# A change to a kernel

A Trainium2 kernel in Tile. Each change is traced through the code before it is run; then its result is given, and at the end why.

## The inputs

From the reference program:

~~~python
D_MODEL = 1024
BATCH = 1
SEQ = 512
DEPTH = 2
N_A_LAYERS = DEPTH // 2
N_B_LAYERS = DEPTH - N_A_LAYERS
M_EXPAND = 2
M_D_INNER = M_EXPAND * D_MODEL
M_HEADDIM = 64
M_HEADS = M_D_INNER // M_HEADDIM
M_GROUPS = 4
M_D_STATE = 128
M_D_CONV = 4
M_CHUNK = 128
M_CONV_DIM = M_D_INNER + 2 * M_GROUPS * M_D_STATE
M_IN_DIM = 2 * M_D_INNER + 2 * M_GROUPS * M_D_STATE + M_HEADS
SB_HEAD_DIM = 64
SB_HEADS = D_MODEL // SB_HEAD_DIM
SB_WIDTH = SB_HEADS * SB_HEAD_DIM
SB_BLOCK = 128
EPS = 1e-6
DEPTH_2 = 1
CHUNK = 64
PLE_DIM = 256
A_HEADS = 4
A_DK = 128
A_DV = 128
A_WIDTH = A_HEADS * A_DV
B_HEADS = 8
B_HD = 64
B_WIDTH = B_HEADS * B_HD
B_LEFT_CHUNKS = 8
B_BAND = (B_LEFT_CHUNKS + 1) * CHUNK
MAX_REL = 128
N_REL = 2 * MAX_REL + 1
D_FF = ((8 * D_MODEL // 3 + 255) // 256) * 256
IN_SIZES = (A_HEADS * A_DK, A_HEADS * A_DK, A_WIDTH, A_WIDTH,
            B_WIDTH, B_WIDTH, B_WIDTH,
            D_MODEL, D_MODEL)
D_IN = sum(IN_SIZES)
_drawn_inputs = setup_inputs
def setup_inputs(seed=0):
    out = dict(first_inputs(seed))
    for name, value in second_inputs(seed + 1).items():
        if name != "x":
            out[name + "_2"] = value
    return out
def setup_inputs(seed=0):
    import zlib
    import numpy as np
    out = dict(_drawn_inputs(seed))
    spreads = {}
    factors = {'ada_b': 4.221,
     'm_conv_b': 8.0,
     'm_d': 2.723,
     'm_norm_g': 3.727,
     'kv_ada_b': 8.0,
     'kv_norm_g': 7.299,
     'norm_mix_g_2': 7.525,
     'hgrn_onorm_g_2': 8.0,
     'attn_qnorm_g_2': 8.0,
     'attn_knorm_g_2': 8.0,
     'attn_rel_bias_2': 6.792,
     'norm_ffn_g_2': 7.11,
     'norm_ple_g_2': 64.0,
     'p_2': 3.873,
     'w_ple_gate_2': 5.779,
     'w_ple_proj_2': 3.864}
    for name, (base, spread) in spreads.items():
        noise = np.random.default_rng([zlib.crc32(name.encode()), seed]).standard_normal(out[name].shape)
        drawn = base * np.exp(spread * noise) if base else spread * noise
        out[name] = __import__('jax').numpy.asarray(drawn.astype(out[name].dtype))
    for name, factor in factors.items():
        out[name] = (out[name] * factor).astype(out[name].dtype)
    return out
~~~

## The kernel

This version passes the check below.

~~~python
from contextlib import ExitStack
import numpy as np
import concourse.bass as bass
import concourse.tile as tile
from concourse import mybir
from concourse._compat import with_exitstack
from concourse.masks import make_identity
F32 = mybir.dt.float32
F32R = mybir.dt.float32r
BF16 = mybir.dt.bfloat16
AF = mybir.ActivationFunctionType
ALU = mybir.AluOpType
AX = mybir.AxisListType
PSUM = bass.MemoryType.PSUM
DRAM = bass.MemoryType.DRAM
P = 128
T = 512
NT = T // P
D = 1024
KD = D // P
EPS = 1e-6
NEG = -1.0e30
PAR = [
    ("c", 8), ("norm_g", 16), ("ada_b", 48), ("kv_ada_b", 16), ("kv_norm_g", 8),
    ("m_conv_b", 24), ("m_conv_w", 96), ("m_norm_g", 16), ("final_g", 8),
    ("norm_mix_g_2", 8), ("hgrn_lb_logits_2", 4), ("hgrn_onorm_g_2", 1),
    ("norm_ffn_g_2", 8), ("norm_ple_g_2", 8), ("m_d", 16), ("qn", 1), ("kn", 1),
]
PCOL = {}
_c = 0
for _n, _w in PAR:
    PCOL[_n] = _c
    _c += _w
NPAR = _c
@with_exitstack
def tile_kernel(ctx: ExitStack, tc: tile.TileContext, a: dict, taps: dict = None):
    nc = tc.nc
    taps = taps or {}
    cnt = [0]
    def maker(pool):
        def mk(shape, dt=F32, tag=None, bufs=None):
            cnt[0] += 1
            kw = {} if bufs is None else {"bufs": bufs}
            return pool.tile(list(shape), dt, tag=tag, name=f"{tag}_{cnt[0]}", **kw)
        return mk
    con = maker(ctx.enter_context(tc.tile_pool(name="con", bufs=1)))
    wpl = maker(ctx.enter_context(tc.tile_pool(name="wpl", bufs=2)))
    slot = maker(ctx.enter_context(tc.tile_pool(name="slot", bufs=NSLOT)))
    sm = maker(ctx.enter_context(tc.tile_pool(name="sm", bufs=2)))
    psm = maker(ctx.enter_context(tc.tile_pool(name="psm", bufs=4, space=PSUM)))
    psx = maker(ctx.enter_context(tc.tile_pool(name="psx", bufs=4, space=PSUM)))
    phase = ExitStack()
    ypl = maker(phase.enter_context(tc.tile_pool(name="ypl", bufs=2)))
    dr = maker(ctx.enter_context(tc.tile_pool(name="dr", bufs=1, space=DRAM)))
    V, A_, G, TE = nc.vector, nc.scalar, nc.gpsimd, nc.tensor
    def S(dt=F32):
        return slot([P, T], dt, tag="s")
    def MM():
        return psm([P, T], F32, tag="mm")
    def PX():
        return psx([P, T], F32, tag="px")
    def tap(name, tiles):
        if name in taps:
            for j, t in enumerate(tiles):
                nc.sync.dma_start(taps[name][j * P:(j + 1) * P, :], t)
    ident = con([P, P], F32, "ident")
    make_identity(nc, ident)
    ones = con([P, P], F32, "ones")
    G.memset(ones, 1.0)
    mhalf = con([P, 8], F32, "mhalf")
    G.memset(mhalf, -0.5)
    up = con([P, P], F32, "up")
    G.memset(up, 1.0)
    G.affine_select(out=up, in_=up, pattern=[[1, P]], compare_op=ALU.is_ge, fill=0.0,
                    base=0, channel_multiplier=-1)
    identb = con([P, P], BF16, "identb")
    V.tensor_copy(identb, ident)
    negm = con([P, P], BF16, "negm")
    G.memset(negm, 0.0)
    G.affine_select(out=negm, in_=negm, pattern=[[-1, P]], compare_op=ALU.is_gt, fill=NEG,
                    base=0, channel_multiplier=1)
    par = con([P, NPAR], F32, "par")
    nc.sync.dma_start(par, a["par"])
    def pc(name, j=0, n=1):
        return par[:, PCOL[name] + j:PCOL[name] + j + n]
    pri, last_mm = [0], [None]
    loaded, ready = {}, {}
    def preload(name, nb, kb):
        raw = wpl([P, 1024], F32, tag="raw")
        nc.sync.dma_start(raw, a[name][nb, kb])
        loaded[name, nb, kb] = raw
    def split_panel(name, nb, kb):
        with ExitStack() as st:
            if (name, nb, kb) in ready:
                return ready[name, nb, kb]
            if pri[0]:
                st.enter_context(tc.high_priority(offset=pri[0]))
            if (name, nb, kb) not in loaded:
                preload(name, nb, kb)
            raw = loaded[name, nb, kb]
            hi = wpl([P, 1024], F32R, tag="hi")
            lo = wpl([P, 1024], F32R, tag="lo")
            A_.copy(hi, raw)
            V.tensor_tensor(lo, raw, hi.bitcast(F32), ALU.subtract)
        return hi, lo
    def mm3(out, wh, wl, xh, xl, start, stop):
        TE.matmul(out, wh, xh, start=start, stop=False)
        TE.matmul(out, wh, xl, start=False, stop=False)
        last_mm[0] = TE.matmul(out, wl, xh, start=False, stop=stop).ins
    def fm(name, blocks, xs, consume, group=1, kbs=None):
        w, kt, nw = (a[name], *PANEL.get(name, (4, 256)))
        kbs = range(w.shape[1]) if kbs is None else kbs
        blocks = list(blocks)
        sets = [blocks[:group]] + [[b] for b in blocks[group:]]
        per = nw // P
        for st in sets:
            ps = None
            for kb in kbs:
                pan = [split_panel(name, nb, kb) for nb in st]
                if ps is None:
                    ps = [[MM() for _ in range(per)] for _ in st]
                if len(st) > 1:
                    order = [(k, i, n) for k in range(kt) for i in range(len(st)) for n in range(per)]
                else:
                    order = [(k, 0, n) for n in range(per) for k in range(kt)]
                for k, i, n in order:
                    kk = (kb - kbs[0]) * kt + k
                    o = k * nw + n * P
                    hi, lo = pan[i]
                    last = kb == kbs[-1] and k == kt - 1
                    mm3(ps[i][n], hi[:, o:o + P], lo[:, o:o + P], xs[kk][0], xs[kk][1], kk == 0, last)
                    if last:
                        consume(st[i] * per + n, ps[i][n])
                        yield
    def go(*gens):
        for g in gens:
            for _ in g:
                pass
    def step(gen, n=1):
        for _ in range(n):
            next(gen, None)
    def mix(a_, b_, na, nb):
        live = [a_, b_]
        while live:
            for g, n in ((a_, na), (b_, nb)):
                if g in live:
                    for _ in range(n):
                        try:
                            next(g)
                        except StopIteration:
                            live.remove(g)
                            break
    def tm(name, nb, xs, consume):
        w = a[name]
        KB = w.shape[1]
        ps = None
        for kb in range(KB):
            hi, lo = split_panel(name, nb, kb)
            if ps is None:
                ps = [MM() for _ in range(NT)]
            for t in range(NT):
                for k in range(2):
                    kk = kb * 2 + k
                    sl = slice(t * P, (t + 1) * P)
                    wh, wl = hi[:, k * T:(k + 1) * T], lo[:, k * T:(k + 1) * T]
                    xh, xl = xs[kk]
                    TE.matmul(ps[t], xh[:, sl], wh, start=kk == 0, stop=False)
                    TE.matmul(ps[t], xh[:, sl], wl, start=False, stop=False)
                    TE.matmul(ps[t], xl[:, sl], wh, start=False, stop=kk == 2 * KB - 1)
                if kb == KB - 1:
                    consume(t, ps[t])
            yield
    def split(x):
        hi, lo = S(F32R), S(F32R)
        A_.copy(hi, x)
        V.tensor_tensor(lo, x, hi.bitcast(F32), ALU.subtract)
        return hi, lo
    def split_scaled(x, col):
        hi, lo = S(F32R), S(F32R)
        A_.activation(hi, x, AF.Copy, scale=col)
        V.scalar_tensor_tensor(lo, x, col, hi.bitcast(F32), ALU.mult, ALU.subtract)
        return hi, lo
    def rsqrt_cols(ssq, n, width, pre=None):
        v = sm([P, 64], F32, tag="st_v")[:, :width]
        if pre is None:
            V.tensor_scalar(v, ssq, 1.0 / n, EPS, ALU.mult, ALU.add)
        else:
            V.tensor_tensor(v, ssq, pre, ALU.mult)
            V.tensor_scalar(v, v, 1.0 / n, EPS, ALU.mult, ALU.add)
        r = sm([P, 64], F32, tag="st_r")[:, :width]
        t = sm([P, 64], F32, tag="st_t")[:, :width]
        if width <= 8:
            G.tensor_tensor(r, v, mhalf[:, :width], ALU.pow)
        else:
            A_.activation(t, v, AF.Sqrt)
            V.reciprocal(r, t)
        V.tensor_tensor(t, r, r, ALU.mult)
        V.scalar_tensor_tensor(t, t, -0.5, v, ALU.mult, ALU.mult)
        V.scalar_tensor_tensor(r, t, 1.5, r, ALU.add, ALU.mult)
        return r
    def col_sums(ps_cols, acc):
        for t in range(NT):
            TE.matmul(ps_cols[:, t:t + 1], acc[:, t * P:(t + 1) * P], ones[:, 0:1],
                      start=True, stop=True)
    def row_cols(ps):
        row = S()
        A_.copy(row[0:1], ps[0:1])
        ps = PX()
        for t in range(NT):
            TE.transpose(ps[:, t:t + 1], row[0:1, t * P:(t + 1) * P], ident[0:1, 0:1])
        return ps
    def rows(r):
        dg = S()
        for t in range(NT):
            V.tensor_scalar(dg[:, t * P:(t + 1) * P], ident, r[:, t:t + 1], None, ALU.mult)
        ps = PX()
        TE.matmul(ps, ones, dg, start=True, stop=True)
        return ps
    def sq_more(acc, x, scale=1.0):
        s = S()
        A_.activation(s, x, AF.Square, scale=scale)
        if acc is None:
            return s
        V.tensor_tensor(acc, acc, s, ALU.add)
        return acc
    def rms_rows(acc):
        pst = PX()
        col_sums(pst, acc)
        r = rsqrt_cols(pst[:, 0:NT], D, NT)
        return rows(r)
    def rms_sb(acc):
        ps = rms_rows(acc)
        rb = S()
        V.tensor_copy(rb, ps)
        return rb
    ct = con([P, KD], F32, "ct")
    cth = con([P, KD], F32, "cth")
    A_.activation(cth, pc("c", 0, 8), AF.Tanh, scale=0.5)
    V.tensor_scalar(cth, cth, 0.5, 0.5, ALU.mult, ALU.add)
    V.tensor_tensor(ct, cth, pc("c", 0, 8), ALU.mult)
    ada = con([P, 64], F32, "ada")
    def ada_panel(nb, kb):
        raw = wpl([P, 1024], F32, tag="araw")
        nc.sync.dma_start(raw, a["w_ada"][nb, kb])
        return raw
    def ada_bias(nb):
        j = nb * 4
        if j < 24:
            return pc("ada_b", j, 4)
        if j < 40:
            return pc("kv_ada_b", j - 24, 4)
        return pc("ada_b", 24 + j - 40, 4)
    def ada_sum(nb, ws, npe=0):
        acc = S()
        ps = PX()
        nv = KD - npe
        for kk in range(nv):
            if kk == 0:
                V.tensor_scalar(acc, ws(kk), ct[:, 0:1], None, ALU.mult)
            else:
                V.scalar_tensor_tensor(acc, ws(kk), ct[:, kk:kk + 1], acc, ALU.mult, ALU.add)
            if kk % 2 == 1:
                yield
        if npe:
            for kk in range(nv, KD):
                TE.matmul(ps[0:1], ct[:, kk:kk + 1], ws(kk), start=kk == nv, stop=False)
            TE.matmul(ps[0:1], ones[:, 0:1], acc, start=False, stop=True)
            yield
            ps = row_cols(ps)
        else:
            col_sums(ps, acc)
        V.tensor_tensor(ada[:, nb * 4:nb * 4 + 4], ps[:, 0:4], ada_bias(nb), ALU.add)
        yield
    def ada_blocks(*nbs):
        for nb in nbs:
            raws = {}
            def ws(kk):
                if kk % 2 == 0:
                    raws[0] = ada_panel(nb, kk // 2)
                return raws[0][:, kk % 2 * T:kk % 2 * T + T]
            yield from ada_sum(nb, ws)
    xT = []
    for k in range(KD):
        t = S()
        nc.sync.dma_start(t, a["xT"][k * P:(k + 1) * P, :])
        xT.append(t)
    first = {}
    for nb in range(4):
        first[nb] = []
        for kk in range(KD):
            t = S()
            nc.sync.dma_start(t, a["w_ada"][nb, kk // 2, :, kk % 2 * T:kk % 2 * T + T])
            first[nb].append(t)
        if nb == 0:
            preload("w_xbc", 2, 0)
            preload("w_xbc", 0, 0)
    NH = 32
    na = con([P, NH], F32, "na")
    G.dma_start(na, a["a_log"].to_broadcast([P, NH]))
    h = []
    g0 = con([P, KD], F32, "g0")
    with tc.manual_schedule():
        ps = PX()
        for k in range(KD):
            sq = S()
            A_.activation(sq, xT[k], AF.Square)
            TE.matmul(ps[0:1], ones[:, 0:1], sq, start=k == 0, stop=k == KD - 1)
        sums = [ada_sum(nb, lambda kk, nb=nb: first[nb][kk], 4) for nb in range(4)]
        step(sums[0], 2)
        cols = row_cols(ps)
        step(sums[0])
        rb = rows(rsqrt_cols(cols[:, 0:NT], D, NT))
        ts = [S() for _ in range(KD)]
        for nb in range(4):
            if nb < 3:
                step(sums[nb + 1], 2)
            for k in (2 * nb, 2 * nb + 1):
                V.tensor_tensor(ts[k], xT[k], rb, ALU.mult)
            go(sums[nb])
            for k in (2 * nb, 2 * nb + 1):
                V.scalar_tensor_tensor(g0[:, k:k + 1], ada[:, 2 * k:2 * k + 1], 1.0,
                                       pc("norm_g", k), ALU.add, ALU.mult)
            for k in (2 * nb, 2 * nb + 1):
                t = ts[k]
                A_.activation(t, t, AF.Identity, scale=g0[:, k:k + 1],
                              bias=ada[:, 2 * k + 1:2 * k + 2])
                h.append(split(t))
                if nb == 0:
                    key = ("w_xbc", 2 - 2 * k, 0)
                    ready[key] = split_panel(*key)
            if nb < 3:
                step(sums[nb + 1])
            if nb == 1:
                A_.activation(na, na, AF.Exp)
    def gain(name, j0, scale0, tag):
        t = con([P, KD], F32, tag)
        for i in (0, 4):
            V.scalar_tensor_tensor(t[:, i:i + 4], ada[:, scale0 + i:scale0 + i + 4], 1.0,
                                   pc(name, j0 + i, 4), ALU.add, ALU.mult)
        return t
    rbx = S()[:8]
    G.dma_start(rbx[:, 0:257], a["rel"])
    rbc = con([8, 1], F32, "rbc")
    V.tensor_copy(rbc, rbx[:, 256:257])
    V.tensor_scalar(rbx[:, 0:257], rbx[:, 0:257], rbc, None, ALU.subtract)
    V.memset(rbx[:, 257:], 0.0)
    rbd = dr([8, T], F32, tag="rbd")
    G.dma_start(rbd, rbx)
    hv = rbd.rearrange("h w -> (h w)")
    cw = con([P, 96], F32, "cw")
    V.tensor_scalar(cw, pc("m_conv_w", 0, 96), 0.5, None, ALU.mult)
    cb = con([P, 24], F32, "cb")
    V.tensor_scalar(cb, pc("m_conv_b", 0, 24), 0.5, None, ALU.mult)
    hp = con([NH, 1], F32, "hp")
    G.dma_start(hp, a["dt_bias"])
    acd = dr([NH, T], F32, tag="acd")
    acT = con([P, NT, NH], F32, "acT")
    ldT = con([P, NT, NH], F32, "ldT")
    def mamba_dt():
        dtp = MM()
        hi, lo = split_panel("w_dt", 0, 0)
        for k in range(KD):
            mm3(dtp, hi[:, k * P:(k + 1) * P], lo[:, k * P:(k + 1) * P], h[k][0], h[k][1],
                k == 0, k == KD - 1)
        zf = S()[:NH]
        V.tensor_scalar(zf, dtp[:NH], hp, None, ALU.add)
        pz = PX()
        for c in range(NT):
            TE.transpose(pz[:, c * NH:(c + 1) * NH], zf[:, c * P:(c + 1) * P], ident[:NH, :NH])
        w = [S() for _ in range(2)]
        z, u, q1, sx, s2, dt_ = [w[i // 4][:, i % 4 * P:i % 4 * P + P] for i in range(6)]
        V.tensor_copy(z, pz[:, 0:NT * NH])
        A_.activation(u, z, AF.Abs)
        A_.activation(u, u, AF.Exp, scale=-1.0)
        V.tensor_scalar(q1, u, 2.0, None, ALU.add)
        V.reciprocal(q1, q1)
        V.tensor_tensor(sx, u, q1, ALU.mult)
        V.tensor_tensor(s2, sx, sx, ALU.mult)
        V.tensor_scalar(q1, s2, 1.0 / 15, None, ALU.mult)
        for c in (13, 11, 9, 7, 5, 3):
            V.scalar_tensor_tensor(q1, q1, 1.0 / c, s2, ALU.add, ALU.mult)
        V.scalar_tensor_tensor(q1, q1, 1.0, sx, ALU.add, ALU.mult)
        V.tensor_scalar(s2, z, 0.0, None, ALU.max)
        V.scalar_tensor_tensor(dt_, q1, 2.0, s2, ALU.mult, ALU.add)
        av = u
        V.scalar_tensor_tensor(av.rearrange("p (c h) -> p c h", c=NT), dt_.rearrange("p (c h) -> p c h", c=NT),
                               -1.0, na.unsqueeze(1).to_broadcast([P, NT, NH]), ALU.mult, ALU.mult)
        pa = PX()
        for c in range(NT):
            TE.matmul(pa[:NH, c * P:(c + 1) * P], av[:, c * NH:(c + 1) * NH], up, start=True, stop=True)
        ar = S()[:NH]
        A_.copy(ar, pa[:NH])
        G.dma_start(acd, ar)
        pb = PX()
        TE.matmul(pb[:, 0:P], up, av, start=True, stop=True)
        ld = ldT.rearrange("p c h -> p (c h)")
        V.tensor_scalar(ld, dt_, 2.0 ** -60, None, ALU.max)
        A_.activation(ld, ld, AF.Ln)
        V.tensor_tensor(ld, ld, z, ALU.min)
        V.tensor_copy(acT.rearrange("p c h -> p (c h)"), pb[:, 0:P])
    def mamba_proj(g, out):
        xsT = ypl([P, NT, T], F32, tag="xsT", bufs=2)
        Y = ypl([P, 4, T], F32, tag="Y", bufs=2)
        BT = S()
        out.update(xsT=xsT, Y=Y, BT=BT)
        def conv(j, ps):
            jj = j % 6
            ch = g * 4 + jj if jj < 4 else (16 + g if jj == 4 else 20 + g)
            u, x = S(), S()
            A_.copy(x, ps)
            A_.activation(u, x, AF.Identity, bias=cb[:, ch:ch + 1], scale=cw[:, 72 + ch:73 + ch])
            for i in (1, 2, 3):
                w = cw[:, (3 - i) * 24 + ch:(3 - i) * 24 + ch + 1]
                V.scalar_tensor_tensor(u[:, i:], x[:, :T - i], w, u[:, i:], ALU.mult, ALU.add)
            th = S()
            A_.activation(th, u, AF.Tanh)
            V.scalar_tensor_tensor(u, th, 1.0, u, ALU.add, ALU.mult)
            out[jj] = u
            if jj < 4:
                A_.activation(Y[:, jj], u, AF.Copy, scale=pc("m_d", g * 4 + jj))
            if jj < 5:
                pt = PX()
                for c in range(NT):
                    TE.transpose(pt[:, c * P:(c + 1) * P], u[:, c * P:(c + 1) * P], ident)
                if jj < 4:
                    A_.copy(xsT[:, :, jj * P:(jj + 1) * P], pt.rearrange("p (c f) -> p c f", c=NT))
                else:
                    A_.copy(BT, pt)
        yield from fm("w_xbc", [g * 3 + 2, g * 3, g * 3 + 1], h, conv, group=2 if g == 0 else 1)
    def mamba_ssd(g, pj):
        xsT, Y, BT, Bf, Cf = pj["xsT"], pj["Y"], pj["BT"], pj[4], pj[5]
        state = None
        for c in range(NT):
            cs = slice(c * P, (c + 1) * P)
            gp = PX()
            TE.matmul(gp[:, 0:P], Bf[:, cs], Cf[:, cs], start=True, stop=True)
            Gm = sm([P, P], F32, tag="Gm")
            V.tensor_tensor(Gm, gp[:, 0:P], up, ALU.mult)
            if c < 3:
                xw = S()
            Es, CEs, bcs = [], [], []
            for q in range(2):
                h0 = g * 8 + q * 4
                bc = ypl([P, 4, P], F32, tag="bc", bufs=4)
                G.dma_start(bc, acd[h0:h0 + 4, cs].unsqueeze(0).to_broadcast([P, 4, P]))
                E = S().rearrange("p (h t) -> p h t", h=4)
                for hh in range(4):
                    A_.activation(E[:, hh], bc[:, hh], AF.Relu, scale=-1.0,
                                  bias=acT[:, c, h0 + hh:h0 + hh + 1])
                for hh in range(4):
                    A_.activation(E[:, hh], E[:, hh], AF.Exp, scale=-1.0,
                                  bias=ldT[:, c, h0 + hh:h0 + hh + 1])
                V.tensor_tensor(E, E, Gm.unsqueeze(1).to_broadcast([P, 4, P]), ALU.mult)
                if c < 3:
                    we = sm([P, 4], F32, tag="we")
                    V.tensor_tensor(we, bc[:, :, P - 1], acT[:, c, h0:h0 + 4], ALU.subtract)
                    V.tensor_tensor(we, we, ldT[:, c, h0:h0 + 4], ALU.add)
                    A_.activation(we, we, AF.Exp)
                    fs = slice(q * 256, (q + 1) * 256)
                    V.tensor_tensor(xw[:, fs].rearrange("p (h d) -> p h d", h=4),
                                    xsT[:, c, fs].rearrange("p (h d) -> p h d", h=4),
                                    we.unsqueeze(2).to_broadcast([P, 4, 64]), ALU.mult)
                if c > 0:
                    A_.activation(bc, bc, AF.Exp)
                    CE = S().rearrange("p (h t) -> p h t", h=4)
                    V.tensor_tensor(CE, bc, Cf[:, cs].unsqueeze(1).to_broadcast([P, 4, P]), ALU.mult)
                    CEs.append(CE)
                Es.append(E)
                bcs.append(bc)
            py = PX()
            for j in range(4):
                for e in range(2):
                    hh = 2 * j + e
                    o = py[e * 64:(e + 1) * 64, j * P:(j + 1) * P]
                    TE.matmul(o, xsT[:, c, hh * 64:(hh + 1) * 64], Es[hh // 4][:, hh % 4],
                              start=True, stop=c == 0)
                if c > 0:
                    for e in range(2):
                        hh = 2 * j + e
                        o = py[e * 64:(e + 1) * 64, j * P:(j + 1) * P]
                        TE.matmul(o, state[:, hh * 64:(hh + 1) * 64], CEs[hh // 4][:, hh % 4],
                                  start=False, stop=True)
            V.tensor_tensor(Y[:, :, cs], Y[:, :, cs], py.rearrange("p (j t) -> p j t", j=4), ALU.add)
            if c < 3:
                pst = PX()
                TE.matmul(pst, BT[:, cs], xw, start=True, stop=True)
                ns = S()
                if c == 0:
                    A_.copy(ns, pst)
                else:
                    for q in range(2):
                        fs = slice(q * 256, (q + 1) * 256)
                        V.tensor_tensor(ns[:, fs].rearrange("p (h d) -> p h d", h=4),
                                        state[:, fs].rearrange("p (h d) -> p h d", h=4),
                                        bcs[q][:, :, P - 1:P].to_broadcast([P, 4, 64]), ALU.mult)
                    V.tensor_tensor(ns, ns, pst, ALU.add)
                state = ns
            yield
    def mamba_z(g, pj):
        def zc(j, ps):
            th = S()
            A_.activation(th, ps, AF.Tanh, scale=0.5)
            V.scalar_tensor_tensor(th, th, 1.0, ps, ALU.add, ALU.mult)
            pj["z", j % 4] = th
        yield from fm("w_z", range(g * 2, g * 2 + 2), h, zc)
    def mamba_norm(g, pj):
        Y = pj["Y"]
        yt = [Y[:, j] for j in range(4)]
        for j in range(4):
            V.scalar_tensor_tensor(yt[j], yt[j], 0.5, pj["z", j], ALU.mult, ALU.mult)
        acc = None
        for y in yt:
            acc = sq_more(acc, y)
        pst = PX()
        col_sums(pst, acc)
        r = rsqrt_cols(pst[:, 0:NT], 512, NT)
        rb = rows(r)
        pj["ym"] = []
        for j in range(4):
            V.scalar_tensor_tensor(yt[j], yt[j], pc("m_norm_g", g * 4 + j), rb, ALU.mult, ALU.mult)
            pj["ym"].append(split(yt[j]))
        tap(f"yn{g}", yt)
    def mamba_out(g, pj):
        def oc(j, ps):
            V.scalar_tensor_tensor(xT[j], ps, ada[:, 16 + j:17 + j], xT[j], ALU.mult, ALU.add)
            if g == 3:
                pj["sq"] = sq_more(pj.get("sq"), xT[j])
        yield from fm("w_mout", range(4), pj["ym"], oc, kbs=[g])
    pj = [{} for _ in range(4)]
    first = mamba_proj(0, pj[0])
    step(first, 4)
    mamba_dt()
    go(first)
    pri[0] = PRI
    for g in range(3):
        ssd = mamba_ssd(g, pj[g])
        ad = ada_blocks(*((4, 5), (6, 7), (8, 9))[g])
        nxt = mamba_proj(g + 1, pj[g + 1])
        if g > 0:
            out = mamba_out(g - 1, pj[g - 1])
        zg = mamba_z(g, pj[g])
        step(ssd)
        for i in range(6):
            step(nxt)
            if i == 2:
                step(ssd)
            step(ad)
        step(ssd)
        for i in range(4):
            if g > 0:
                step(out, 2)
            step(ad)
        go(ssd)
        go(zg, ad)
        mamba_norm(g, pj[g])
    pd = dr([D, T], F32, tag="pd")
    ph = []
    for k in range(2):
        t = S()
        nc.sync.dma_start(t, a["pT"][k * P:(k + 1) * P, :])
        ph.append(split(t))
    def ple_out(j, ps):
        s = S()
        A_.copy(s, ps)
        G.dma_start(pd[j * P:(j + 1) * P, :], s)
    ple = fm("w_ple_proj", range(2), ph, ple_out)
    ssd, zg, out = mamba_ssd(3, pj[3]), mamba_z(3, pj[3]), mamba_out(2, pj[2])
    for i in range(4):
        step(ssd)
        step(zg)
    step(out, 4)
    mamba_norm(3, pj[3])
    go(out)
    step(ple, PLE1)
    go(mamba_out(3, pj[3]))
    x1 = xT
    tap("x1", x1)
    phase.close()
    vpl = maker(ctx.enter_context(tc.tile_pool(name="vpl", bufs=8, reuse_waits="tile")))
    def VS():
        return vpl([P, T], F32, tag="vs")
    zeros = vpl([P, T], F32, tag="zeros", bufs=1)
    G.memset(zeros, 0.0)
    rst = vpl([P, T], F32, tag="rst", bufs=1)
    G.memset(rst, 1.0)
    G.memset(rst.rearrange("p (c t) -> p c t", c=NT)[:, :, 0:1], 0.0)
    def spill(tiles, tag):
        d = dr([len(tiles) * P, T], F32, tag=tag)
        for j, t in enumerate(tiles):
            G.dma_start(d[j * P:(j + 1) * P, :], t)
        return d
    def unspill(d, n):
        out = []
        for j in range(n):
            t = S()
            nc.sync.dma_start(t, d[j * P:(j + 1) * P, :])
            out.append(t)
        return out
    gk = gain("kv_norm_g", 0, 32, "gk")
    rb = rms_rows(pj[3]["sq"])
    with tc.issue_after(last_mm[0]):
        go(ple)
    hk, xr = [], []
    for k in range(KD):
        x = S()
        V.tensor_tensor(x, x1[k], rb, ALU.mult)
        xr.append(x)
        t = S()
        A_.activation(t, x, AF.Identity, scale=gk[:, k:k + 1], bias=ada[:, 24 + k:25 + k])
        hk.append(split(t))
    x1d = spill(x1, "x1d")
    vt = {}
    def vproj():
        for nb in range(2):
            def vc(t, ps, nb=nb):
                vt[t, nb] = VS()
                A_.copy(vt[t, nb], ps)
            yield from tm("w_v", nb, hk, vc)
    kf, qf, sz = {}, {}, {}
    def kc(j, ps):
        kf[j] = S()
        A_.copy(kf[j], ps)
    def qc(j, ps):
        qf[j] = S()
        A_.activation(qf[j], ps, AF.Copy, scale=0.125)
    def szc(j, ps):
        s = S()
        A_.activation(s, ps, AF.Sigmoid)
        V.tensor_tensor(s, s, ps, ALU.mult)
        sz[j] = s
    osb = []
    def sb_pair(pr):
        banks = [[(0, 3, 0)], [(1, 3, 0)], [(0, 0, 0), (0, 2, P)], [(1, 0, 0), (1, 2, P)],
                 [(0, 1, 0)], [(1, 1, 0)]]
        at = {}
        for bk in banks:
            ps = PX()
            for e, i, o in bk:
                n = (i + 1) * P
                hs_ = slice(e * 64, (e + 1) * 64)
                TE.matmul(ps[:, o:o + n], qf[pr][hs_, i * P:(i + 1) * P], kf[pr][hs_, 0:n],
                          start=True, stop=False)
                TE.matmul(ps[:, o + n - P:o + n], identb, negm, start=False, stop=True)
            w = bk[-1][2] + (bk[-1][1] + 1) * P
            sg = S()
            A_.activation(sg[:, :w], ps[:, :w], AF.Sigmoid)
            r = S()
            A_.activation(r[:, :w], ps[:, :w], AF.Sigmoid, scale=-1.0)
            for e, i, o in bk:
                n = (i + 1) * P
                seg = r[:, o:o + n]
                V.tensor_tensor_scan(seg[:, ::-1], seg[:, ::-1], zeros[:, :n], 1.0, ALU.mult, ALU.add)
            V.tensor_tensor(sg[:, :w - 1], sg[:, :w - 1], r[:, 1:w], ALU.mult)
            for e, i, o in bk:
                at[e, i] = (sg, o)
        po = PX()
        aT = {}
        for grp in ([(0, 0)], [(1, 0)], [(0, 1), (0, 3)], [(1, 1), (1, 3)], [(0, 2), (1, 2)]):
            pt = PX()
            o = 0
            s = S()
            for e, j in grp:
                aT[e, j] = (s, o)
                for i in range(j, NT):
                    src, so = at[e, i]
                    TE.transpose(pt[:, o:o + P], src[:, so + j * P:so + (j + 1) * P], ident)
                    o += P
            if grp[0][1] == 0:
                V.tensor_copy(s[:, :o], pt[:, :o])
            else:
                A_.copy(s[:, :o], pt[:, :o])
        for j in range(NT):
            n = (NT - j) * P
            for e in range(2):
                s, o = aT[e, j]
                TE.matmul(po[e * 64:(e + 1) * 64, j * P:], vt[j, pr // 4][:, pr % 4 * P + e * 64:pr % 4 * P + (e + 1) * 64],
                          s[:, o:o + n], start=j == 0, stop=j == NT - 1)
        if "osb" in taps:
            t = S()
            V.tensor_copy(t, po)
            nc.sync.dma_start(taps["osb"][pr * P:(pr + 1) * P, :], t)
        V.tensor_tensor(sz[pr], sz[pr], po, ALU.mult)
        osb.append(split(sz[pr]))
    hs = []
    def sb_in():
        yield from ada_blocks(10, 11, 12, 13)
        g1 = gain("norm_g", 8, 48, "g1")
        for k in range(KD):
            V.tensor_scalar(xr[k], xr[k], g1[:, k:k + 1], ada[:, 40 + k:41 + k], ALU.mult, ALU.add)
            hs.append(split(xr[k]))
            yield
    mix(vproj(), sb_in(), 1, 2)
    go(fm("w_k", range(4), hk, kc))
    for nb in range(4):
        go(fm("w_sbin", [nb], hs, qc))
        go(fm("w_sbin", [4 + nb], hs, lambda j, ps: szc(j - 8, ps)))
        for pr in (2 * nb, 2 * nb + 1):
            sb_pair(pr)
        if nb < 2:
            go(ada_blocks(14 + nb))
    fm_g = con([P, KD], F32, "fm_g")
    V.tensor_tensor(fm_g, pc("final_g", 0, KD), pc("norm_mix_g_2", 0, KD), ALU.mult)
    x2, hm, sq = [], [], {}
    x1 = unspill(x1d, KD)
    def x2c(j, ps):
        V.scalar_tensor_tensor(x1[j], ps, ada[:, 56 + j:57 + j], x1[j], ALU.mult, ALU.add)
        x2.append(x1[j])
        hm.append(split_scaled(x1[j], fm_g[:, j:j + 1]))
        sq[1] = sq_more(sq.get(1), x1[j])
        sq[2] = sq_more(sq.get(2), x1[j], pc("final_g", j))
    go(fm("w_sbout", range(4), osb, x2c))
    tap("x2", x2)
    pst = PX()
    col_sums(pst, sq[1])
    col_sums(pst[:, NT:], sq[2])
    r1 = rsqrt_cols(pst[:, 0:NT], D, NT)
    rr = sm([P, NT], F32, tag="rr")
    V.tensor_tensor(rr, r1, r1, ALU.mult)
    r2 = rsqrt_cols(pst[:, NT:2 * NT], D, NT, pre=rr)
    r12 = con([P, NT], F32, "r12")
    V.tensor_tensor(r12, r1, r2, ALU.mult)
    ps12 = rows(r12)
    rb12 = S()
    V.tensor_copy(rb12, ps12)
    rb1 = rows(r1)
    xf = x2
    for k in range(KD):
        V.scalar_tensor_tensor(xf[k], x2[k], pc("final_g", k), rb1, ALU.mult, ALU.mult)
    tap("xf", xf)
    xfd = spill(xf, "xfd")
    lbc = con([P, 4], F32, "lbc")
    lbe = con([P, 4], F32, "lbe")
    lbr = vpl([P, 4], F32, tag="lbr", bufs=1)
    j = PCOL["hgrn_lb_logits_2"]
    G.dma_start(lbr, a["par"][:, j:j + 4])
    V.tensor_tensor(lbe, lbr, lbr, ALU.subtract)
    A_.activation(lbe, lbe, AF.Exp)
    V.reciprocal(lbc, lbe)
    V.tensor_tensor(lbe, lbe, lbc, ALU.mult)
    V.tensor_tensor(lbe, lbe, lbe, ALU.subtract)
    lba = con([P, 4], F32, "lba")
    lbo = con([P, 4], F32, "lbo")
    lbm = con([P, 4], F32, "lbm")
    lbu = con([P, 4], F32, "lbu")
    V.tensor_scalar(lbo, lbe, -1.0, 1.0, ALU.mult, ALU.add)
    V.tensor_scalar(lbm, lbe, 0.0, None, ALU.is_gt)
    V.tensor_scalar(lbu, lbm, 0.7, None, ALU.mult)
    V.tensor_scalar(lba, lbe, 2.0 ** -60, None, ALU.max)
    A_.activation(lba, lba, AF.Ln)
    V.tensor_tensor(lba, lba, lbm, ALU.mult)
    V.tensor_scalar(lbm, lbm, 1.0, 3.0e38, ALU.subtract, ALU.mult)
    V.tensor_tensor(lba, lba, lbm, ALU.add)
    lf, qa, fu, ka = {}, {}, {}, {}
    def fc(j, ps):
        x = S()
        V.tensor_tensor(x, ps, rb12, ALU.mult)
        lf[j], fu[j], ka[j] = x, S(), S()
        A_.activation(fu[j], x, AF.Sigmoid)
        A_.activation(ka[j], x, AF.Sigmoid, scale=-1.0)
        V.tensor_scalar(fu[j], fu[j], 2.0 ** -100, None, ALU.max)
        V.tensor_scalar(x, x, lba[:, j:j + 1], lbu[:, j:j + 1], ALU.max, ALU.add)
        V.tensor_scalar(ka[j], ka[j], lbo[:, j:j + 1], None, ALU.mult)
    go(fm("w_fa", range(2), hm, fc, group=2))
    def qac(j, ps):
        qa[j] = S()
        V.scalar_tensor_tensor(qa[j], ps, float(128.0 ** -0.5), rb12, ALU.mult, ALU.mult)
    go(fm("w_qa", range(2), hm, qac))
    for j in range(4):
        A_.activation(fu[j], fu[j], AF.Ln, scale=lbo[:, j:j + 1], bias=lbe[:, j:j + 1])
        V.tensor_tensor(lf[j], lf[j], fu[j], ALU.min)
    def tcopy(dst):
        def f(t, ps):
            A_.activation(dst[t], ps, AF.Copy, scale=r12[:, t:t + 1])
        return f
    it = [VS() for _ in range(NT)]
    iproj = tm("w_ia", 0, hm, tcopy(it))
    Bt = []
    for q in range(4):
        HH = S().rearrange("p (h w) -> p h w", h=2)
        G.dma_start(HH, bass.AP(hv.tensor, hv.offset + 1 + q * 2 * T, [[1, P], [T, 2], [1, 256]]))
        G.memset(HH[0:64, :, 0:64], NEG)
        Bt.append(HH)
    oraw = {}
    lm = []
    for l in range(7):
        hl = 1 << l
        m = con([P, 64], mybir.dt.int32, f"lm{l}")
        t1 = vpl([P, 64], F32, tag="lmt", bufs=2)
        G.memset(t1, 1.0)
        nb = 64 // hl
        v = t1.rearrange("p (b i) -> p b i", b=nb)
        G.affine_select(out=v, in_=v, pattern=[[-2 * hl, nb], [0, hl]], compare_op=ALU.is_ge,
                        fill=0.0, base=0, channel_multiplier=1)
        G.affine_select(out=v, in_=v, pattern=[[2 * hl, nb], [0, hl]], compare_op=ALU.is_gt,
                        fill=0.0, base=hl, channel_multiplier=-1)
        V.tensor_copy(m, t1)
        lm.append(m)
    idm = con([P, P], mybir.dt.int32, "idm")
    V.tensor_copy(idm, ident)
    def hgrn(j):
        k = ka[j]
        b = S()
        V.tensor_tensor_scan(b, rst, lf[j], 0.0, ALU.mult, ALU.add)
        q = qa[j]
        M = S()
        V.tensor_copy(M, zeros)
        pd_ = PX()
        for c in range(NT):
            cs = slice(c * P, (c + 1) * P)
            TE.matmul(pd_[:, cs], k[:, cs], q[:, cs], start=True, stop=True)
        V.copy_predicated(M.rearrange("p (c t) -> p c t", c=NT),
                          idm.unsqueeze(1).to_broadcast([P, NT, P]),
                          pd_.rearrange("p (c t) -> p c t", c=NT))
        for l in range(7):
            hl = 1 << l
            nb = T // (2 * hl)
            def vw(x):
                return x.rearrange("p (b w) -> p b w", w=2 * hl)
            W = S()
            bm = vw(b)[:, :, hl - 1:hl].to_broadcast([P, nb, hl])
            V.tensor_tensor(vw(W)[:, :, 0:hl], bm, vw(b)[:, :, 0:hl], ALU.subtract)
            V.tensor_tensor(vw(W)[:, :, hl:], vw(b)[:, :, hl:], bm, ALU.subtract)
            A_.activation(W, W, AF.Exp)
            V.tensor_tensor(vw(W)[:, :, 0:hl], vw(W)[:, :, 0:hl], vw(k)[:, :, 0:hl], ALU.mult)
            V.tensor_tensor(vw(W)[:, :, hl:], vw(W)[:, :, hl:], vw(q)[:, :, hl:], ALU.mult)
            yield
            pa = PX()
            for c in range(NT):
                cs = slice(c * P, (c + 1) * P)
                TE.matmul(pa[:, c * 64:(c + 1) * 64], W[:, cs], vw(W[:, cs])[:, :, hl:],
                          start=True, stop=True)
            V.copy_predicated(M.rearrange("p (c b w) -> p c b w", c=NT, w=2 * hl)[:, :, :, hl:],
                              lm[l].rearrange("p (b i) -> p b i", i=hl).unsqueeze(1)
                              .to_broadcast([P, NT, 64 // hl, hl]),
                              pa[:, 0:256].rearrange("p (c b i) -> p c b i", c=NT, i=hl))
            yield
        bt = b.rearrange("p (c t) -> p c t", c=NT)[:, :, P - 1:P]
        Ek = S()
        V.tensor_tensor(Ek.rearrange("p (c t) -> p c t", c=NT), bt.to_broadcast([P, NT, P]),
                        b.rearrange("p (c t) -> p c t", c=NT), ALU.subtract)
        A_.activation(Ek, Ek, AF.Exp)
        V.tensor_tensor(Ek, Ek, k, ALU.mult)
        Eq = S()
        A_.activation(Eq, b, AF.Exp)
        V.tensor_tensor(Eq, Eq, q, ALU.mult)
        eb = sm([P, NT], F32, tag="eb")
        A_.activation(eb, bt.rearrange("p c o -> p (c o)"), AF.Exp)
        pk = PX()
        for c in range(NT - 1):
            TE.transpose(pk[:, c * P:(c + 1) * P], Ek[:, c * P:(c + 1) * P], ident)
        EkT = S()
        A_.copy(EkT[:, :384], pk[:, :384])
        po = PX()
        psS = PX()
        st = None
        for c in range(NT):
            cs = slice(c * P, (c + 1) * P)
            iv = it[c][:, j * P:(j + 1) * P]
            TE.matmul(po[:, cs], iv, M[:, cs], start=True, stop=c == 0)
            if c > 0:
                TE.matmul(po[:, cs], st, Eq[:, cs], start=False, stop=True)
            if c < NT - 1:
                TE.matmul(psS[:, cs], EkT[:, cs], iv, start=True, stop=True)
                ns = sm([P, P], F32, tag="hst")
                if c == 0:
                    V.tensor_copy(ns, psS[:, cs])
                else:
                    V.scalar_tensor_tensor(ns, st, eb[:, c:c + 1], psS[:, cs], ALU.mult, ALU.add)
                st = ns
        o = S()
        A_.copy(o, po)
        oraw[j] = o
        yield
    qk = {}
    def qkc(which):
        def f(t, ps):
            x = S()
            A_.activation(x, ps, AF.Copy, scale=r12[:, t:t + 1])
            sq = S()
            A_.activation(sq, x, AF.Square)
            ss = sm([P, 8], F32, tag="ss")
            V.tensor_reduce(ss, sq.rearrange("p (h d) -> p h d", h=8), AX.X, ALU.add)
            r = rsqrt_cols(ss, 64, 8)
            V.tensor_tensor(x.rearrange("p (h d) -> p h d", h=8),
                            x.rearrange("p (h d) -> p h d", h=8),
                            r.unsqueeze(2).to_broadcast([P, 8, 64]), ALU.mult)
            qk[which, t] = x
        return f
    vbt = [VS() for _ in range(NT)]
    hgs = [hgrn(j) for j in range(4)]
    mix(iproj, hgs[0], 1, 2)
    mix(tm("w_qb", 0, hm, qkc("q")), hgs[1], 1, 2)
    mix(tm("w_kb", 0, hm, qkc("k")), hgs[2], 1, 2)
    mix(tm("w_vb", 0, hm, tcopy(vbt)), hgs[3], 1, 2)
    tap("oraw", [oraw[j] for j in range(4)])
    qn8 = con([P, 1], F32, "qn8")
    V.tensor_scalar(qn8, pc("qn"), 0.125, None, ALU.mult)
    qkf = {}
    for which in "qk":
        for j in range(4):
            pt = PX()
            for t in range(NT):
                TE.transpose(pt[:, t * P:(t + 1) * P], qk[which, t][:, j * P:(j + 1) * P], ident)
            s = S()
            A_.activation(s, pt, AF.Copy, scale=qn8 if which == "q" else pc("kn"))
            qkf[which, j] = s
    ob = []
    def band_pair(pr):
        pT = {}
        for e in range(2):
            hh = 2 * pr + e
            hs_ = slice(e * 64, (e + 1) * 64)
            for i in range(NT):
                n = (i + 1) * P
                ps = PX()
                TE.matmul(ps[:, 0:n], qkf["q", pr][hs_, i * P:(i + 1) * P], qkf["k", pr][hs_, 0:n],
                          start=True, stop=True)
                nn = min(256, n)
                V.tensor_tensor(ps[:, n - nn:n], ps[:, n - nn:n],
                                Bt[hh // 2][:, hh % 2, 0:nn][:, ::-1], ALU.add)
                mx = sm([P, 1], F32, tag="mx", bufs=4)
                V.tensor_reduce(mx, ps[:, 0:n], AX.X, ALU.max, negate=True)
                p = S()
                den = sm([P, 1], F32, tag="den", bufs=4)
                A_.activation(p[:, 0:n], ps[:, 0:n], AF.Exp, bias=mx, accum_out=den)
                V.reciprocal(den, den)
                V.tensor_scalar(p[:, 0:n], p[:, 0:n], den, None, ALU.mult)
                pT[e, i] = p
                yield
        po = PX()
        aT = {}
        for grp in ([(0, 0)], [(1, 0)], [(0, 1), (0, 3)], [(1, 1), (1, 3)], [(0, 2), (1, 2)]):
            pt = PX()
            o = 0
            s = S()
            for e, j in grp:
                aT[e, j] = (s, o)
                for i in range(j, NT):
                    TE.transpose(pt[:, o:o + P], pT[e, i][:, j * P:(j + 1) * P], ident)
                    o += P
            if grp[0][1] == 0:
                V.tensor_copy(s[:, :o], pt[:, :o])
            else:
                A_.copy(s[:, :o], pt[:, :o])
        for j in range(NT):
            n = (NT - j) * P
            for e in range(2):
                s, o = aT[e, j]
                TE.matmul(po[e * 64:(e + 1) * 64, j * P:], vbt[j][:, pr * P + e * 64:pr * P + (e + 1) * 64],
                          s[:, o:o + n], start=j == 0, stop=j == NT - 1)
        t = S()
        A_.copy(t, po)
        ob.append(split(t))
        tap(f"ob{pr}", [t])
        yield
    def band():
        for pr in range(4):
            yield from band_pair(pr)
    bnd = band()
    ga = {}
    def gac(j, ps):
        x, th = S(), S()
        V.tensor_tensor(x, ps, rb12, ALU.mult)
        A_.activation(th, x, AF.Tanh, scale=0.5)
        V.scalar_tensor_tensor(x, th, 1.0, x, ALU.add, ALU.mult)
        ga[j] = x
    oa = []
    def onorm(j):
        acc = sq_more(None, oraw[j])
        pst = PX()
        col_sums(pst, acc)
        r = rsqrt_cols(pst[:, 0:NT], 128, NT)
        V.tensor_scalar(r, r, 0.5, None, ALU.mult)
        rb = rows(r)
        V.scalar_tensor_tensor(oraw[j], oraw[j], pc("hgrn_onorm_g_2"), rb, ALU.mult, ALU.mult)
        V.tensor_tensor(oraw[j], oraw[j], ga[j], ALU.mult)
        tap(f"oa{j}", [oraw[j]])
        oa.append(split(oraw[j]))
    gates = {}
    def gtc(j, ps):
        th = S()
        V.tensor_tensor(th, ps, rb12, ALU.mult)
        A_.activation(th, th, AF.Tanh, scale=0.5)
        V.tensor_scalar(th, th, 0.5, 0.5, ALU.mult, ALU.add)
        gates[j] = th
    gg = fm("w_ga", range(2), hm, gac)
    for j in range(4):
        step(bnd, 2)
        step(gg)
        onorm(j)
    mix(fm("w_gates", range(8), hm, gtc), bnd, 2, 3)
    def bac(j, ps):
        V.tensor_tensor(gates[j], gates[j], ps, ALU.mult)
    go(fm("w_branch_a", range(4), oa, bac))
    mg = []
    def bbc(j, ps):
        V.tensor_tensor(gates[8 + j], gates[8 + j], ps, ALU.mult)
        V.tensor_tensor(gates[j], gates[j], gates[8 + j], ALU.add)
        mg.append(split(gates[j]))
    go(fm("w_branch_b", range(4), ob, bbc))
    x3 = []
    xf = unspill(xfd, KD)
    h2, h3 = [], []
    def x3c(j, ps):
        V.tensor_tensor(xf[j], ps, xf[j], ALU.add)
        x3.append(xf[j])
        sq["x3"] = sq_more(sq.get("x3"), xf[j])
        h2.append(split_scaled(xf[j], pc("norm_ffn_g_2", j)))
    go(fm("w_out", range(4), mg, x3c))
    tap("x3", x3)
    rb = rms_sb(sq["x3"])
    sg_, ff = {}, {}
    def gc(j, ps):
        x, th = S(), S()
        V.tensor_tensor(x, ps, rb, ALU.mult)
        A_.activation(th, x, AF.Tanh, scale=0.5)
        V.scalar_tensor_tensor(x, th, 1.0, x, ALU.add, ALU.mult)
        sg_[j] = x
    def uc(j, ps):
        x = S()
        V.tensor_tensor(x, ps, rb, ALU.mult)
        V.scalar_tensor_tensor(x, sg_[j], 0.5, x, ALU.mult, ALU.mult)
        ff[j] = split(x)
    def x4c(half):
        def f(j, ps):
            V.tensor_tensor(x3[j], ps, x3[j], ALU.add)
            if half:
                sq["x4"] = sq_more(sq.get("x4"), x3[j])
                h3.append(split_scaled(x3[j], pc("norm_ple_g_2", j)))
        return f
    for half in range(2):
        for nb in range(6 * half, 6 + 5 * half):
            go(fm("w_fgate", [nb], h2, gc))
            go(fm("w_fup", [nb], h2, uc))
        go(fm("w_fdown", range(2), [ff[j] for j in (range(12), range(12, 22))[half]], x4c(half),
              kbs=(range(6), range(6, 11))[half]))
    x4 = x3
    tap("x4", x4)
    rb = rms_sb(sq["x4"])
    def plec(j, ps):
        th = S()
        V.tensor_tensor(th, ps, rb, ALU.mult)
        A_.activation(th, th, AF.Tanh, scale=0.5)
        V.tensor_scalar(th, th, 0.5, 0.5, ALU.mult, ALU.add)
        pl = S()
        G.dma_start(pl, pd[j * P:(j + 1) * P, :])
        V.tensor_tensor(th, th, pl, ALU.mult)
        V.tensor_tensor(th, th, x4[j], ALU.add)
        nc.sync.dma_start(a["out"][j * P:(j + 1) * P, :], th)
    go(fm("w_pgate", range(4), h3, plec, group=2))
NSLOT = 58
PRI = 200
PLE1 = 0
PANEL = {"w_fdown": (2, 512), "w_ple_proj": (2, 512)}
def layout(I):
    def pan(w, kt, nw):
        K, N = w.shape
        w = w.reshape(K // (kt * P), kt, P, N // nw, nw)
        return np.ascontiguousarray(w.transpose(3, 0, 2, 1, 4)).reshape(N // nw, K // (kt * P), P, kt * nw)
    o = {}
    turn = np.arange(2048).reshape(2, 8, P)[::-1].transpose(1, 0, 2).reshape(-1)
    cols = {
        "c": I["c"], "norm_g": I["norm_g"],
        "ada_b": np.concatenate([I["ada_b"][0][turn], I["ada_b"][0][2048:], I["ada_b"][1]]), "kv_ada_b": I["kv_ada_b"],
        "kv_norm_g": I["kv_norm_g"], "m_conv_b": I["m_conv_b"], "m_conv_w": I["m_conv_w"],
        "m_norm_g": I["m_norm_g"], "final_g": I["final_g"], "norm_mix_g_2": I["norm_mix_g_2"],
        "hgrn_lb_logits_2": I["hgrn_lb_logits_2"], "hgrn_onorm_g_2": I["hgrn_onorm_g_2"],
        "norm_ffn_g_2": I["norm_ffn_g_2"], "norm_ple_g_2": I["norm_ple_g_2"],
        "m_d": np.repeat(I["m_d"].reshape(-1), 64),
        "qn": np.tile(I["attn_qnorm_g_2"].reshape(-1), 2),
        "kn": np.tile(I["attn_knorm_g_2"].reshape(-1), 2),
    }
    o["par"] = np.ascontiguousarray(np.concatenate([cols[n].reshape(-1, P) for n, _ in PAR]).T)
    o["dt_bias"] = np.ascontiguousarray(I["m_dt_bias"].reshape(32, 1))
    o["a_log"] = np.ascontiguousarray(I["m_a_log"].reshape(1, 32))
    o["rel"] = I["attn_rel_bias_2"][0]
    o["xT"] = np.ascontiguousarray(I["x"][0].T)
    o["pT"] = np.ascontiguousarray(I["p_2"][0, 0].T)
    o["w_ada"] = pan(np.concatenate([I["ada_w"][0][:, turn], I["ada_w"][0][:, 2048:], I["kv_ada_w"],
                                     I["ada_w"][1]], 1), 2, 512)
    mi = I["m_in_w"][0]
    o["w_z"] = pan(mi[:, :2048], 4, 256)
    order = []
    for g in range(4):
        order += list(range(2048 + g * 512, 2048 + (g + 1) * 512))
        order += list(range(4096 + g * P, 4096 + (g + 1) * P))
        order += list(range(4608 + g * P, 4608 + (g + 1) * P))
    o["w_xbc"] = pan(mi[:, order], 4, 256)
    o["w_dt"] = pan(np.concatenate([mi[:, 5120:5152], mi[:, 5024:5120]], 1), 8, 128)
    o["w_mout"] = pan(I["m_out_w"][0], 4, 256)
    o["w_k"] = pan(I["kv_w"][:, :1024], 4, 256)
    o["w_v"] = pan(I["kv_w"][:, 1024:], 2, 512)
    o["w_sbin"] = pan(I["sb_in_w"][0], 4, 256)
    o["w_sbout"] = pan(I["sb_out_w"][0], 4, 256)
    wi = I["w_in_2"][0]
    o["w_qa"] = pan(wi[:, 0:512], 4, 256)
    o["w_fa"] = pan(wi[:, 512:1024], 4, 256)
    o["w_ia"] = pan(wi[:, 1024:1536], 2, 512)
    o["w_ga"] = pan(wi[:, 1536:2048], 4, 256)
    o["w_qb"] = pan(wi[:, 2048:2560], 2, 512)
    o["w_kb"] = pan(wi[:, 2560:3072], 2, 512)
    o["w_vb"] = pan(wi[:, 3072:3584], 2, 512)
    o["w_gates"] = pan(wi[:, 3584:5632], 4, 256)
    o["w_branch_a"] = pan(I["w_branch_a_2"][0], 4, 256)
    o["w_branch_b"] = pan(I["w_branch_b_2"][0], 4, 256)
    o["w_out"] = pan(I["w_out_2"][0], 4, 256)
    o["w_fgate"] = pan(I["w_ffn_gate_2"][0], 4, 256)
    o["w_fup"] = pan(I["w_ffn_up_2"][0], 4, 256)
    o["w_fdown"] = pan(I["w_ffn_down_2"][0], 2, 512)
    o["w_pgate"] = pan(I["w_ple_gate_2"][0], 4, 256)
    o["w_ple_proj"] = pan(I["w_ple_proj_2"][0], 2, 512)
    return o
def kernel(**inputs):
    import concourse.bacc as bacc
    from concourse.bass_utils import run_bass_kernel_spmd
    arrays = layout({k: np.asarray(v) for k, v in inputs.items()})
    nc = bacc.Bacc("TRN2", target_bir_lowering=False, num_devices=1)
    aps = {k: nc.dram_tensor(k, v.shape, mybir.dt.from_np(v.dtype), kind="ExternalInput").ap()
           for k, v in arrays.items()}
    aps["out"] = nc.dram_tensor("out", (D, T), F32, kind="ExternalOutput").ap()
    with tile.TileContext(nc) as tc:
        tile_kernel(tc, aps)
    r = run_bass_kernel_spmd(nc, [arrays], core_ids=[0])
    return np.ascontiguousarray(r.results[0]["out"].T)[None]
~~~

## The check

Each version is built for the chip and then run in the instruction-level simulator with its race detector on. The run must end, and the outputs must be finite and agree with the reference within bounds. A version can fail by a data race, a semaphore race, a deadlock, NaN or inf, wrong values, a read of memory that it has not written, or a refusal by the build. The simulator fills memory that was never written with NaN and refuses most reads of bytes that still belong to an earlier tile. Tile gives a tile its slot at its first write; tiles of one tag take their slots in the order in which the code first writes them, while other ready work may be reordered; a deadlock over slots is found when the kernel is built.

## Change 1, to the kernel above

~~~diff
--- before.py
+++ after.py
@@ -419,14 +419,23 @@
             if jj < 4:
                 A_.activation(Y[:, jj], u, AF.Copy, scale=pc("m_d", g * 4 + jj))
             if jj < 5:
-                pt = PX()
-                for c in range(NT):
-                    TE.transpose(pt[:, c * P:(c + 1) * P], u[:, c * P:(c + 1) * P], ident)
-                if jj < 4:
-                    A_.copy(xsT[:, :, jj * P:(jj + 1) * P], pt.rearrange("p (c f) -> p c f", c=NT))
-                else:
-                    A_.copy(BT, pt)
-        yield from fm("w_xbc", [g * 3 + 2, g * 3, g * 3 + 1], h, conv, group=2 if g == 0 else 1)
+                late.append(lambda: turn(jj, u))
+        def turn(jj, u):
+            pt = PX()
+            for c in range(NT):
+                TE.transpose(pt[:, c * P:(c + 1) * P], u[:, c * P:(c + 1) * P], ident)
+            if jj < 4:
+                A_.copy(xsT[:, :, jj * P:(jj + 1) * P], pt.rearrange("p (c f) -> p c f", c=NT))
+            else:
+                A_.copy(BT, pt)
+        late = []
+        for _ in fm("w_xbc", [g * 3 + 2, g * 3, g * 3 + 1], h, conv, group=2 if g == 0 else 1):
+            yield
+            while len(late) > LATE:
+                late.pop(0)()
+        for f in late:
+            yield
+            f()
     def mamba_ssd(g, pj):
         xsT, Y, BT, Bf, Cf = pj["xsT"], pj["Y"], pj["BT"], pj[4], pj[5]
         state = None
@@ -1049,7 +1058,8 @@
         nc.sync.dma_start(a["out"][j * P:(j + 1) * P, :], th)
     go(fm("w_pgate", range(4), h3, plec, group=2))
 NSLOT = 58
-PRI = 200
+PRI = 100
+LATE = 1
 PLE1 = 0
 PANEL = {"w_fdown": (2, 512), "w_ple_proj": (2, 512)}
 def layout(I):
~~~

### Trace

**Step 1. The diff, hunk by hunk.**
- In `conv`, the PX bank, four transposes and the copy into `xsT` or `BT` become `late.append(lambda: turn(jj, u))`. Touched: PSUM tag "px", slot tag "s" (`u`, `BT`), ypl tag "xsT".
- A new `turn(jj, u)` holds the moved body unchanged.
- `yield from fm(...)` becomes a loop that yields, then pops from `late` while it is longer than `LATE`, followed by a tail that yields before each leftover entry.
- `PRI` goes from 200 to 100, and `LATE = 1` is added at module level.
- Unchanged: the main loop over `g`, including every `step(nxt)`.

**Step 2. Do the deferred lambdas see the right `jj` and `u`?**
Each call of `conv` has its own `jj` and `u`, and `lambda: turn(jj, u)` closes over that call's cells. `jj = j % 6` is set once per call. `u` is bound once by `u, x = S(), S()`; later lines write through it and do not rebind it. `late = []` and `def turn` both run in the generator body before `fm` produces its first trip, so both names are bound when `conv` uses them. `LATE` is a module global, set before `kernel` is called. The binding is sound.

**Step 3. How many times does the new `mamba_proj` yield?**
`w_xbc` has 1024 rows in panels of kt = 4, so there are two `kb` values. nw = 256 gives `per` = 2, and three blocks give six consumes. `fm` runs `consume(...)` and then `yield`, so there are six yields. For g >= 1 the blocks are g*3+2, g*3, g*3+1, so `jj` arrives as 4, 5, 0, 1, 2, 3. By hand, for g = 1:
- next 1: conv(4), late = [4], yield.
- next 2: length 1 is not above 1; conv(5) appends nothing because of `if jj < 5`; yield.
- next 3: conv(0), late = [4, 0], yield.
- next 4: pop and run turn(4), which writes `BT`; conv(1), late = [0, 1], yield.
- next 5: run turn(0); conv(2), late = [1, 2], yield.
- next 6: run turn(1); conv(3), late = [2, 3], yield.
- next 7: run turn(2); `fm` ends; the tail yields with late = [3].
- next 8: run turn(3); the generator ends.

All transposes therefore need eight calls of `next`. In the old form, six calls had already issued everything.

**Step 4. Who drives the generator for g = 0?**
`step(first, 4)` makes four calls, `mamba_dt()` follows, then `go(first)` iterates to exhaustion. With group = 2 the first set consumes 4, 5, 0, 1 and the second 2, 3, giving the same `jj` order. `go` passes calls 7 and 8, so turn(2) and turn(3) run. All 512 feature columns of `xsT` for group 0 are written before `mamba_ssd(0, ...)` is traced. Group 0 is complete.

**Step 5. Who drives it for groups 1, 2 and 3?**
Can anything make calls 7 and 8? The only driver is
`nxt = mamba_proj(g + 1, pj[g + 1])`
and then
`for i in range(6): step(nxt)`.
`step` defaults to n = 1, so six calls are made. The rest of the body names `ssd`, `ad`, `out` and `zg`: `go(ssd)`, `go(zg, ad)`, `mamba_norm`. No `go(nxt)` is printed there, and none after the loop, where only `ssd`, `zg`, `out` and `ple` are advanced. On the next trip `nxt` is rebound and the suspended generator is dropped.

By Step 3, after six calls `late` still holds the entries for jj = 2 and jj = 3. Their transposes and copies are never traced. For groups 1, 2 and 3, `xsT[:, :, 256:512]` has no writer at all. `BT` and columns 0:256 do have one, from calls 4 to 6.

**Step 6. Who reads those columns?**
In `mamba_ssd(1, pj[1])`, c = 0, q = 1: `fs = slice(256, 512)` and
`V.tensor_tensor(xw[:, fs]..., xsT[:, c, fs]..., we...)`
reads the missing half. Then
`TE.matmul(o, xsT[:, c, hh * 64:(hh + 1) * 64], Es[hh // 4][:, hh % 4], ...)`
with hh = 4 to 7 uses columns 256 to 511 as the stationary operand. The same reads recur for c = 1, 2, 3 and for groups 2 and 3. They are unconditional, on every schedule.

**Step 7. What do those bytes hold?**
`xsT` has bufs = 2 in `ypl`. Group 0 takes one slot and group 1 the other by first write, group 1's first write being turn(0). `ypl` opens at the start, and no earlier tile of this tag used the second slot, so group 1's columns 256:512 are never-written memory, filled with NaN. Group 2 reuses group 0's slot, where the missing half still holds group 0's data, a read that the simulator refuses. Group 3 repeats this on group 1's slot. So both forms occur: an unwritten read first, then a stale one. If group 1's read were merely carried on, `py` would put NaN into `Y`, through `V.tensor_tensor(Y[:, :, cs], Y[:, :, cs], py..., ALU.add)`, and on through `mamba_norm`.

**Step 8. Remaining places.**
Do the held `u` tiles exhaust the 58 slots? For a middle trip: `xT` 8, `h` 16, `ym` of the previous group 8, `BT`/`Bf`/`Cf` of two groups 6, SSD temporaries about 7, conv temporaries 3, an ada accumulator 1. That is about 49, and at most two pending `u` add to it. No slot cycle shows from this count.

Are the transposes in `turn` legal? The body is unchanged: fp32 input, `ident` of fp32, four 128-column pieces in one 2 KiB PX bank. The Trainium skill's PSUM page limits one matmul output to one bank, and 512 fp32 fills exactly that. The copies out go through ScalarE, which that page allows to read PSUM. Neither operands nor engines are new.

Does `PRI` matter? It only feeds `tc.high_priority(offset=pri[0])` around the weight splits and supplies no data.

Do `Bf` and `Cf` survive? `out[jj] = u` still runs inside `conv`, so `pj[4]` and `pj[5]` are set by call 2.

**Step 9. Weighing.**
One fault is certain: the new loop needs eight advances while the unchanged caller gives six, so half of `xsT` is unwritten for three of four groups. It will be met first in `mamba_ssd(1, ...)`, as a read of never-written memory, with refused stale reads in group 2 behind it. NaN in the results is the consequence and the nearest alternative label. A deadlock or operand refusal is not supported by anything printed. The forecast is a failure by an unwritten read.

Verdict before the run: it reads memory that it has not written, or goes out of bounds (chance of passing: 2 in 100).

### Result

The version read memory that it had not written, or went out of bounds.

~~~text
RuntimeError: Attempt to read data for sbuf tensor xsT_191_804 (id: 165) accessed memory that's uninitialized
~~~

## Trying a fix

Steps 3, 5 and 7 found this fault: `xsT_191_804` is likely group 1's `xsT`, whose last two `turn` entries never run because six calls replace the needed eight. The repair must exhaust `nxt` in each trip, before the next group's SSD.

~~~diff
--- before.py
+++ after.py
@@ -556,4 +556,5 @@
             step(ad)
         step(ssd)
+        go(nxt)
         for i in range(4):
             if g > 0:
~~~

`go(nxt)` makes the seventh and eighth calls, so `turn` runs for jj = 2 and 3 and all 512 columns of `xsT` are written for groups 1 to 3 before any read. Group 0 already drained. No new tile is added beyond the PX banks of the former code; two held `u` tiles keep the count near 51 of 58. An unseen slot cycle or race is the remaining risk, and it looks small. Chance of passing: 91 in 100.

The patched version passed the check.

The run confirms that with `go(nxt)` no unwritten read remains and that the build found no slot deadlock; the patched version was not run on a chip. The patch cures the fault by supplying the missing writes. Each convolution's transposes stay deferred, but `turn` for jj = 2 and 3 is now traced back to back, with no `step(out, 2)` or `step(ad)` between them. No other printed place needs mending.

## Why change 1 failed

The check forbids a read of memory that the kernel has not written. That rule decides the case, and the missing write follows from the code alone. Before the change each `conv` with `jj < 5` made its own transposes and copy, so six calls sufficed.

On a chip the result would be wrong too: the instructions do not exist, and the matmuls would take whatever bytes lie there.

The trace in hindsight. Steps 3 and 5 decided it, and their count of eight calls against six holds.

Step 6 has one slip: "The same reads recur for c = 1, 2, 3". The `xw` product sits under `if c < 3`, so at c = 3 only the matmul reads `xsT`.

Step 7's unwritten read in group 1 fits the message, which names neither the group nor the reader. Its stale read in group 2 was not reached, since the run had stopped. Step 7 also errs in "Group 3 repeats this on group 1's slot": group 1 never wrote that half, so group 3 would again meet never-written bytes, not stale ones. The patched version writes those columns in every group, so it has neither read.

Step 8's slot total of about 49 is only an estimate, but the failing version reached simulation and the patched version passed, so neither had a slot deadlock.

To carry over. When work inside a generator is deferred behind its yields, recount the `next` calls it needs and compare them with every driver, especially fixed-count `step` loops that never exhaust it.
